# A change to a kernel

A Trainium2 kernel in Tile. Each change is traced through the code before it is run; then its result is given, and at the end why.

## The inputs

From the reference program:

~~~python
D_MODEL = 2048
BATCH = 1
SEQ = 256
DEPTH = 1
MEM_LEN = 256
RMS_EPS = 1e-6
DN_HEAD_DIM = 128
DN_WIDTH = D_MODEL // 2
DN_HEADS = DN_WIDTH // DN_HEAD_DIM
DN_CONV = 4
DN_CHUNK = 64
RW_HEAD_DIM = 64
RW_WIDTH = D_MODEL - DN_WIDTH
RW_HEADS = RW_WIDTH // RW_HEAD_DIM
RW_DECAY_LORA = 64
RW_AAA_LORA = 64
RW_GATE_LORA = 128
RW_GN_EPS = 64e-5
DN_COLS = 4 * DN_WIDTH + 2 * DN_HEADS
RW_COLS = 3 * RW_WIDTH + RW_DECAY_LORA + RW_AAA_LORA + RW_GATE_LORA
IN_COLS = DN_COLS + RW_COLS
XA_HEADS = 4
XA_HEAD_DIM = 128
XA_WIDTH = XA_HEADS * XA_HEAD_DIM
FFN_HIDDEN = 4 * D_MODEL
GROUP_WIDTH = 128
HEAD_DIM = 128
D_GMLP = D_MODEL // 4
D_SB = D_MODEL // 4
D_MIX = D_GMLP + D_SB
N_GMLP_GROUPS = D_GMLP // GROUP_WIDTH
N_SB_HEADS = D_SB // HEAD_DIM
N_MIX_GROUPS = D_MIX // GROUP_WIDTH
D_IN = 2 * D_GMLP + 3 * D_SB
SPLIT_POINTS = (D_GMLP, 2 * D_GMLP, 2 * D_GMLP + D_SB, 2 * D_GMLP + 2 * D_SB)
CHUNK = 128
Q_BLOCK = 128
N_GROUPS = 4
EXPERTS_PER_GROUP = 8
TOP_K = 2
def setup_inputs(seed=0):
    out = dict(first_inputs(seed))
    for name, value in second_inputs(seed + 1).items():
        if name != "x":
            out[name + "_2"] = value
    return out
def setup_inputs(seed=0):
    import zlib
    import numpy as np
    out = dict(_drawn_inputs(seed))
    spreads = {}
    factors = {'dn_norm_w': 4.649,
     'rw_w2': 8.0,
     'rw_a2': 3.218,
     'rw_k_k': 5.137,
     'rw_k_a': 4.595,
     'rw_ln_w': 5.496,
     'rw_ln_b': 6.326,
     'xa_norm_w': 8.0,
     'mem_norm_w': 8.0,
     'ffn_norm_w': 2.835,
     'norm1_g_2': 6.053,
     'gm_norm_g_2': 8.0,
     'gm_bs_2': 4.02,
     'q_norm_g_2': 8.0,
     'k_norm_g_2': 8.0,
     'out_norm_g_2': 5.765,
     'norm2_g_2': 4.299,
     'b_group_2': 8.0,
     'b_route_2': 8.0}
    for name, (base, spread) in spreads.items():
        noise = np.random.default_rng([zlib.crc32(name.encode()), seed]).standard_normal(out[name].shape)
        drawn = base * np.exp(spread * noise) if base else spread * noise
        out[name] = jnp.asarray(drawn.astype(out[name].dtype))
    for name, factor in factors.items():
        out[name] = (out[name] * factor).astype(out[name].dtype)
    return out
~~~

## The kernel

This version passes the check below. Parts that the changes do not touch are left out, as marked.

~~~python
from contextlib import ExitStack
import numpy as np
import concourse.bacc as bacc
import concourse.bass as bass
import concourse.tile as tile
from concourse import bass_utils, mybir
from concourse._compat import with_exitstack
F32 = mybir.dt.float32
F32R = mybir.dt.float32r
I32 = mybir.dt.int32
U32 = mybir.dt.uint32
AF = mybir.ActivationFunctionType
# ... lines 13 to 20 left out
def _units(w, cols=512, kc=4):
# ... lines 22 to 66 left out
    same = half[:, None] == half[None, :]
# ... lines 68 to 93 left out
    add("ebase", row(np.tile([64, 128, 192], 32)))
    CST["second"] = (first, off - first)
    return np.ascontiguousarray(np.concatenate(parts, axis=1))
def pack(i):
# ... lines 98 to 104 left out
    dn = lambda t, h: w[:, t * 1024 + h * 128: t * 1024 + h * 128 + 128]
# ... lines 106 to 109 left out
    cols = []
# ... lines 111 to 133 left out
    gu = np.concatenate([f("w_gate_2")[0], f("w_up_2")[0]], axis=2)
# ... lines 135 to 141 left out
class Prog:
    def __init__(self, ctx, tc, ins, out, dumps=None):
        self.ctx, self.tc, self.nc, self.ins, self.out = ctx, tc, tc.nc, ins, out
        self.dumps = dumps or {}
    def pool(self, name, bufs=1, space=None):
        kw = {"space": space} if space else {}
        return self.ctx.enter_context(self.tc.tile_pool(name=name, bufs=bufs, **kw))
    def c(self, name):
        if name in ("st", "inc"):
            return self.c("scm")[:, 128:192] if name == "st" else self.c("scm")[:, 192:256]
        o, n = CST[name]
        first = CST["second"][0]
        return self.cst2[:, o - first:o - first + n] if o >= first else self.cst[:, o:o + n]
# ... lines 155 to 157 left out
    def dump(self, name, ap):
        if name in self.dumps:
            self.nc.sync.dma_start(self.dumps[name], ap)
# ... lines 161 to 163 left out
        self.rawp = self.pool("raw", 3)
# ... lines 165 to 176 left out
        self.mxp = ctx.enter_context(self.tc.tile_pool(name="mx", bufs=1, space=PSUM))
        self.mxbufs = tags
        self.mxtag = next(iter(tags))
    def mx(self, tag=None):
        tag = tag or self.mxtag
        return self.mxp.tile([128, 512], F32, tag=tag, name="mx", bufs=self.mxbufs[tag])
    def acc(self):
        return self.accp.tile([128, 1024], F32, tag="acc", name="acc")
    def mm(self, out, lhsT, rhs, start=True, stop=True):
        return self.nc.tensor.matmul(out, lhsT=lhsT, rhs=rhs, start=start, stop=stop, skip_group_check=True)
# ... lines 187 to 195 left out
        for _ in range(3):
# ... lines 197 to 204 left out
    def wsplit(self, src, ncol):
        nc = self.nc
        nk = src.shape[1]
        r = self.rawp.tile([128, 2048], F32, tag="raw", name="raw")
        nc.sync.dma_start(r[:, :nk * ncol], src.rearrange("p a c -> p (a c)"))
        kper = 1024 // ncol if 1024 % ncol == 0 else 2
        for j in range(0, nk, kper):
# ... lines 212 to 214 left out
            rs = r[:, j * ncol:j * ncol + n]
# ... lines 216 to 219 left out
    def gemm_To(self, srcs, uh, ul, outs, widths):
        ncol = sum(widths)
        kg = srcs[0].shape[1]
        nk = kg * len(srcs)
        offs = [sum(widths[:j]) for j in range(len(widths))]
        for g, src in enumerate(srcs):
# ... lines 226 to 242 left out
        for g, src in enumerate(srcs):
# ... lines 244 to 261 left out
        for tb in range(2):
# ... lines 263 to 314 left out
        ps = self.mx()
# ... lines 316 to 334 left out
    def rw_small(self, acc):
        nc = self.nc
        P = self.rwp
        raw = P.tile([128, 3, 257], F32, tag="praw", name="praw", bufs=2)
# ... lines 339 to 368 left out
        self.bias = b
    def rw_unit(self, u, praw, oT):
        nc = self.nc
        P = self.rwp
# ... lines 373 to 384 left out
        ps = self.mx()
# ... lines 386 to 395 left out
        nc.scalar.activation(pi, cs, AF.Exp, bias=self.bias[:, 0:1], scale=EXPM05)
        px, pw = pwx[:, :, 0:64], pwx[:, :, 1:65]
        pc = pwx[:, :, 64:65]
        ps = self.mx()
# ... lines 400 to 405 left out
        kk = t1()
        nc.scalar.activation(kk, k, AF.Copy, scale=pc_("k_k"))
        sq = t1()
        nc.scalar.activation(sq, kk, AF.Square)
        ps = self.mx()
# ... lines 411 to 422 left out
        rk = t1()
        nc.vector.scalar_tensor_tensor(rk, r, self.rwc[:, 2, u:u + 1], k2, ALU.mult, ALU.mult)
        ps = self.mx()
# ... lines 426 to 429 left out
        for nm, src, sc in (("vt", v, 1.0), ("ktt", kt, 1.0), ("btt", bb, -1.0)):
# ... lines 431 to 490 left out
        ps = self.mx()
# ... lines 492 to 494 left out
        ps = self.mx()
        self.mm(ps[:, 0:256], self.c("hones"), sq)
        rs = t2()
        nc.scalar.activation(rs, ps[:, 0:256], AF.Ln, bias=self.bias[:, 1:2], scale=1.0 / 64.0)
        nc.scalar.activation(rs, rs, AF.Exp, scale=-0.5)
# ... lines 500 to 502 left out
        ps = self.mx()
        self.mm(ps[:, 0:256], lora[:, 1], self.sg)
        nc.vector.tensor_tensor(oT[:, 8 + u], y, ps[:, 0:256], ALU.mult)
    def dn_gates(self, acc):
        nc = self.nc
        P = self.dnp
        gT = P.tile([16, 256], F32, tag="sqq", name="gT", bufs=1)
        nc.scalar.copy(gT, acc[0:16, 0:256])
        ps = self.mx()
        for tb in range(2):
# ... lines 513 to 516 left out
        G = lambda tag: P.tile([128, 2, 8], F32, tag=tag, name=tag, bufs=1)
# ... lines 518 to 520 left out
        nc.scalar.activation(e, ax, AF.Exp, scale=-1.0)
        nc.scalar.activation(e, e, AF.Ln, bias=self.bias[:, 2:3])
# ... lines 523 to 530 left out
        ps = self.mx()
# ... lines 532 to 570 left out
    def dn_head(self, h, kq, vz, oT):
        nc = self.nc
        P = self.dnp
# ... lines 574 to 590 left out
        nc.scalar.activation(s2, yy, AF.Tanh, scale=0.5)
        nc.vector.scalar_tensor_tensor(s2, s2, 1.0, yy, ALU.add, ALU.mult)
        ps = self.mx()
        for j, src in ((0, 0), (1, 2)):
# ... lines 595 to 600 left out
        for tb in range(2):
# ... lines 602 to 605 left out
        for tb in range(2):
            self.mm(psq[:, tb:tb + 1], sq[:, tb * 128:tb * 128 + 128], self.ones[:, 0:1], start=(tb == 0))
        S = lambda tag: self.smp.tile([128, 2], F32, tag=tag, name=tag)
        xk, ik, rk2, sv, sn, skd = S("xk"), S("ik"), S("rk2"), S("sv"), S("sn"), S("skd")
        nc.vector.tensor_scalar(xk, kss, 4e-6, None, ALU.add)
        rk = self.rsqrt(xk, 2, "d")
# ... lines 612 to 619 left out
        for tb in range(2):
            nc.scalar.activation(vt[:, tb], p4[:, 1, tb], AF.Copy, scale=sv[:, tb:tb + 1])
            nc.vector.tensor_scalar(kd[:, tb], p4[:, 0, tb], skd[:, tb:tb + 1], None, ALU.mult)
        ps = self.mx()
# ... lines 624 to 628 left out
        at = P.tile([128, 2, 64], F32, tag="dat", name="dat")
        for tb in range(2):
# ... lines 631 to 636 left out
        for n in range(4):
# ... lines 638 to 640 left out
            if n:
# ... lines 642 to 647 left out
                nc.scalar.activation(t1[tr_], ps[tr_, 128:256], AF.Copy, scale=self.egc[tr_, tb, h:h + 1])
# ... lines 649 to 658 left out
            if n < 3:
                p2 = self.mx()
                self.mm(p2[:, 0:128], kd[tr_, tb], vn[tr_])
                ns = P.tile([128, 128], F32, tag="dst", name="dst")
                if n:
                    nc.vector.scalar_tensor_tensor(ns, st, self.egl[:, hf, tb, h:h + 1], p2[:, 0:128], ALU.mult, ALU.add)
                else:
                    nc.vector.tensor_copy(ns, p2[:, 0:128])
# ... lines 667 to 669 left out
        for tb in range(2):
            nc.scalar.activation(jk[:, tb], ot[:, tb], AF.Square, accum_out=oss[:, tb:tb + 1])
        fx = S("fx")
        nc.vector.scalar_tensor_tensor(fx, oss, 1.0 / 128.0, qs, ALU.mult, ALU.add)
        fr = self.rsqrt(fx, 2, "e")
        ps = self.mx()
        for tb in range(2):
            nc.scalar.activation(ot[:, tb], ot[:, tb], AF.Copy, scale=fr[:, tb:tb + 1])
            self.tr(ps[:, tb * 128:tb * 128 + 128], ot[:, tb])
        nc.vector.scalar_tensor_tensor(oT[:, h], ps[:, 0:256], self.dnw, zz, ALU.mult, ALU.mult)
    def load_rows(self):
        nc = self.nc
        self.dnrow = self.cp.tile([128, 16], F32, name="dnrow")
        nc.sync.dma_start(self.dnrow, self.ins["dnrow"].partition_broadcast(128).rearrange("p a c -> p (a c)"))
        self.dnw = self.cp.tile([128, 1], F32, name="dnw")
        nc.vector.tensor_scalar(self.dnw, self.p("dn_w"), 0.5, None, ALU.mult)
    def norm_T(self, src, w, uh, ul):
        nc = self.nc
        rs = self.rstd(src)
        for tb in range(2):
            for q in range(2):
                s = slice(q * 1024, q * 1024 + 1024)
                if q:
                    nc.scalar.activation(src[:, tb, s], src[:, tb, s], AF.Copy, scale=rs[:, tb:tb + 1])
                else:
                    nc.vector.tensor_scalar(src[:, tb, s], src[:, tb, s], rs[:, tb:tb + 1], None, ALU.mult)
        self.to_T([src[:, tb] for tb in range(2)], w, uh, ul)
    def mod_init(self):
# ... lines 698 to 700 left out
        nc.sync.dma_start(sc[:, 0], self.ins["c"])
        nc.scalar.activation(sc[:, 1], sc[:, 0], AF.Tanh, scale=0.5)
# ... lines 703 to 705 left out
    def mod_half(self, j):
# ... lines 707 to 709 left out
        nc.sync.dma_start(a[0:2], self.ins["bmod"][j])
        for k in range(16):
            w = self.modp.tile([128, 1024], F32, tag="mraw", name="mraw")
            nc.sync.dma_start(w, self.ins["wmod"][j, k])
            nc.vector.scalar_tensor_tensor(a, w, self.silc[:, k:k + 1], a, ALU.mult, ALU.add)
        for g in range(2):
# ... lines 716 to 719 left out
            nc.vector.tensor_reduce(self.modc[:, j // 2, o:o + 4], ps.rearrange("p (c x) -> p c x", c=4),
                                    mybir.AxisListType.X, ALU.add)
    def row_bcast(self, col, dst):
        nc = self.nc
        for g in range(4):
            ps = self.mx()
            for c in range(4):
                k = g * 4 + c
                self.mm(ps[:, c * 128:c * 128 + 128], col[:, k:k + 1].to_broadcast([128, 128]), self.ident, start=(c == 0))
            nc.vector.tensor_copy(dst[:, g * 512:g * 512 + 512], ps)
    def phase1(self):
        self.bp = self.pool("b16", 3)
        with ExitStack() as ctx:
            self.psum(ctx, 0, {"acc": 2, "rwa": 2, "rwb": 2, "dn": 2})
            self.smp = ctx.enter_context(self.tc.tile_pool(name="small1", bufs=3))
            self.rwp = ctx.enter_context(self.tc.tile_pool(name="rwp", bufs=1))
            self.dnp = ctx.enter_context(self.tc.tile_pool(name="dnp", bufs=2))
            return self.mixers()
    def mixers(self):
        nc = self.nc
        b16 = self.b16
        xt = b16()
        for tb in range(2):
            for q in range(2):
                nc.sync.dma_start(xt[:, tb, q * 1024:q * 1024 + 1024], self.ins["x"][tb * 128:tb * 128 + 128, q * 1024:q * 1024 + 1024])
# ... lines 745 to 747 left out
        uh, ul = r16(b16(F32R)), r16(b16(F32R))
        self.norm_T(xt, lambda c: self.p("mix_w", c), uh, ul)
        oT = r16(b16())
        acc, acg = self.mx("acc"), self.mx("dn")
        self.gemm_To([self.ins["win_s"][g] for g in range(4)], uh, ul, [acc[:, 0:256], acc[:, 256:512], acg[:16, 0:256]],
                     (128, 128, 16))
        self.mxtag = "dn"
        self.rw_small(acc)
        self.dn_gates(acg)
        rw, cur = [], None
        gemm = lambda q: self.gemm_T2([self.ins["win"][q, g] for g in range(2)], uh, ul)
        for u in range(8):
            while len(rw) < 3 * u + 3:
                acc = gemm(len(rw) // 2)
                for b in range(2):
# ... lines 763 to 765 left out
                    nc.scalar.copy(praw[:, len(rw) % 3, 1:257], acc[:, b * 256:b * 256 + 256])
                    rw.append(praw)
# ... lines 768 to 771 left out
    def b16(self, dt=F32):
        return self.bp.tile([128, 2, D], dt, tag="b16", name="b16")
    def cols(self, q):
        return slice(q * 512, q * 512 + 512)
    def final_piece(self, q):
        nc = self.nc
        for tb in range(2):
            hs = self.h[:, tb, self.cols(q)]
            nc.scalar.activation(self.mx(), hs, AF.Square, accum_out=self.ss1[:, tb, q:q + 1])
            nc.vector.tensor_tensor(hs, hs, self.wf[:, self.cols(q)], ALU.mult)
            nc.scalar.activation(self.mx(), hs, AF.Square, accum_out=self.ss2[:, tb, q:q + 1])
    def final_init(self):
        self.wf = self.row_slot()
        self.nc.sync.dma_start(self.wf, self.ins["wf"].partition_broadcast(128).rearrange("p a c -> p (a c)"))
        self.ss1 = self.smp.tile([128, 2, 4], F32, tag="ss1", name="ss1", bufs=1)
        self.ss2 = self.smp.tile([128, 2, 4], F32, tag="ss2", name="ss2", bufs=1)
    def add_h(self, acc, q, scale=None):
        nc = self.nc
        for tb in range(2):
            hs = self.h[:, tb, self.cols(q)]
            if scale is None:
                nc.vector.tensor_tensor(hs, acc[:, tb * 512:tb * 512 + 512], hs, ALU.add)
            else:
                nc.vector.scalar_tensor_tensor(hs, acc[:, tb * 512:tb * 512 + 512], scale[:, tb:tb + 1], hs, ALU.mult, ALU.add)
    def mem_kv(self):
# ... lines 797 to 804 left out
        for tb in range(2):
            t = self.rawp.tile([128, 2048], F32, tag="raw", name="raw")
            nc.sync.dma_start(t, self.ins["mem"][tb * 128:tb * 128 + 128])
            mt.append(t)
            self.sumsq(t, ss[:, tb])
        rs = self.rstd_from(ss)
        for tb in range(2):
            nc.scalar.activation(mt[tb], mt[tb], AF.Copy, scale=rs[:, tb:tb + 1])
        mh, ml = r16(self.b16(F32R)), r16(self.b16(F32R))
        self.to_T(mt, lambda c: self.p("mem_w", c), mh, ml)
        for j in range(2):
            acc = self.gemm_T2([self.ins["wk"][j, g] for g in range(2)], mh, ml)
            nc.scalar.copy(self.kT[:, 2 * j:2 * j + 2], acc.rearrange("p (h t) -> p h t", h=2))
        accs = [self.mx(), self.mx()]
        self.gemm_No([self.ins["wv"][g] for g in range(4)], mh, ml, accs)
        for tb in range(2):
            nc.scalar.copy(self.vm[:, tb], accs[tb])
    def xattn(self):
        nc = self.nc
        r16 = lambda a: a.rearrange("p b (k t) -> p (b k) t", t=256)
        with ExitStack() as ctx:
            P = ctx.enter_context(self.tc.tile_pool(name="xa", bufs=2))
            uh, ul = r16(self.b16(F32R)), r16(self.b16(F32R))
            self.to_T([self.h[:, 0], self.h[:, 1]], lambda c: self.p("xa_w", c), uh, ul)
            rs = self.rstd(self.h)
            sc = self.smp.tile([128, 2], F32, tag="xsc", name="xsc")
            nc.vector.tensor_scalar(sc, rs, 128.0 ** -0.5, None, ALU.mult)
            nsc = self.smp.tile([128, 2], F32, tag="xnsc", name="xnsc")
            nc.vector.tensor_scalar(nsc, sc, -1.0, None, ALU.mult)
            acc = self.gemm_T([self.ins["wq"][g] for g in range(4)], uh, ul)
            qT = P.tile([128, 4, 256], F32, tag="qT", name="qT", bufs=1)
            nc.scalar.copy(qT, acc.rearrange("p (h t) -> p h t", h=4))
            xh = P.tile([128, 4, 256], F32R, tag="xh", name="xh", bufs=1)
            xl = P.tile([128, 4, 256], F32R, tag="xl", name="xl", bufs=1)
            for h in range(4):
# ... lines 840 to 842 left out
                S = lambda tag: self.smp.tile([128, 2], F32, tag=tag, name=tag)
                mxv, nb, sm, ri = S("xmx"), S("xnb"), S("xsm"), S("xri")
                nc.vector.tensor_reduce(mxv, ps.rearrange("p (b m) -> p b m", b=2), mybir.AxisListType.X, ALU.max)
                nc.vector.tensor_tensor(nb, mxv, nsc, ALU.mult)
                pr = P.tile([128, 2, 256], F32, tag="pr", name="pr")
                for tb in range(2):
                    nc.scalar.activation(pr[:, tb], ps[:, tb * 256:tb * 256 + 256], AF.Exp, bias=nb[:, tb:tb + 1],
                                         scale=sc[:, tb:tb + 1], accum_out=sm[:, tb:tb + 1])
                nc.vector.reciprocal(ri, sm)
                for tb in range(2):
                    nc.vector.tensor_scalar(pr[:, tb], pr[:, tb], ri[:, tb:tb + 1], None, ALU.mult)
                ps = self.mx()
                for mb in range(2):
                    for tb in range(2):
                        self.tr(ps[:, mb * 256 + tb * 128:mb * 256 + tb * 128 + 128], pr[:, tb, mb * 128:mb * 128 + 128])
# ... lines 858 to 862 left out
                self.hilo(ps[:, 0:256], xh[:, h], xl[:, h])
            for q in range(4):
                acc = self.gemm_N([self.ins["wo"][q, 0]], xh, xl)
                self.add_h(acc, q)
    def ffn(self, extra):
        nc = self.nc
        r16 = lambda a: a.rearrange("p b (k t) -> p (b k) t", t=256)
        with ExitStack() as ctx:
            P = ctx.enter_context(self.tc.tile_pool(name="ffn", bufs=2))
            uh, ul = r16(self.b16(F32R)), r16(self.b16(F32R))
            self.to_T([self.h[:, 0], self.h[:, 1]], lambda c: self.p("ffn_w", c), uh, ul)
            rs = self.rstd(self.h)
            r2 = self.smp.tile([128, 2], F32, tag="r2", name="r2")
            nc.vector.tensor_tensor(r2, rs, rs, ALU.mult)
            def first(g):
                xh = P.tile([128, 8, 256], F32R, tag="fh", name="fh")
                xl = P.tile([128, 8, 256], F32R, tag="fl", name="fl")
                for j in range(2):
                    acc = self.gemm_T([self.ins["w1"][g * 2 + j, k] for k in range(4)], uh, ul)
                    for b in range(2):
# ... lines 883 to 888 left out
                        nc.scalar.copy(xh[:, s], y)
                        nc.vector.tensor_tensor(xl[:, s], y, xh[:, s], ALU.subtract)
                return xh, xl
            def second(g, xh, xl):
                for q in range(4):
                    acc = self.gemm_N([self.ins["w2"][q, g * 2 + k] for k in range(2)], xh, xl)
# ... lines 895 to 898 left out
            cur = first(0)
            for g in range(8):
                nxt = first(g + 1) if g < 7 else None
                for _ in range(2):
                    if extra:
                        extra.pop(0)()
                second(g, *cur)
                cur = nxt
    def later(self):
        self.psum(self.ctx, 2, {"mx": 2, "mg": 1, "lg": 1})
# ... lines 909 to 911 left out
    def phase2(self, oT):
# ... lines 913 to 915 left out
        for tb in range(2):
            nc.sync.dma_start(self.h[:, tb], self.ins["x"][tb * 128:tb * 128 + 128])
        oh, ol = r16(self.b16(F32R)), r16(self.b16(F32R))
        for g in range(8):
            s = slice(g * 2, g * 2 + 2)
            self.hilo(oT[:, s], oh[:, s], ol[:, s])
        for q in range(4):
            acc = self.gemm_N([self.ins["wout"][q, g] for g in range(4)], oh, ol)
            self.add_h(acc, q)
        self.dump("h1", self.h)
        self.xattn()
        self.dump("h2", self.h)
        self.mod_init()
        with ExitStack() as ctx:
            self.modp = ctx.enter_context(self.tc.tile_pool(name="modp", bufs=2))
            self.ffn([lambda j=j: self.mod_half(j) for j in range(12)])
        self.dump("h3", self.h)
        self.dump("modc", self.modc)
    def to_T_ab(self, xn, a, b, uh, ul, pool):
        nc = self.nc
        for c in range(16):
# ... lines 937 to 941 left out
            nc.scalar.copy(uh[:, c, :], f)
            nc.vector.tensor_tensor(ul[:, c, :], f, uh[:, c, :], ALU.subtract)
    def rms_T(self, x, pool):
# ... lines 945 to 948 left out
        for j in range(2):
# ... lines 950 to 952 left out
            nc.scalar.activation(r[:, s], ps, AF.Ln, scale=1.0 / 128.0, bias=self.eps)
        nc.scalar.activation(r, r, AF.Exp, scale=-0.5)
# ... lines 955 to 957 left out
    def ab(self, scale, g, name):
        a = self.smp.tile([128, 16], F32, tag=name, name=name, bufs=1)
        self.nc.vector.scalar_tensor_tensor(a, scale, 1.0, g, ALU.add, ALU.mult)
        return a
    def c2(self):
# ... lines 963 to 966 left out
        nc.sync.dma_start(self.cst2, self.ins["cst"][:, first:first + n])
        self.eps = self.c2p.tile([128, 1], F32, name="eps")
        nc.vector.memset(self.eps, 1e-6)
    def block2(self):
# ... lines 971 to 974 left out
        with ExitStack() as ctx:
            P = ctx.enter_context(self.tc.tile_pool(name="b2", bufs=1))
            gmw = P.tile([128, 4, 128], F32, name="gmw")
            nc.sync.dma_start(gmw, self.ins["gmw"])
            gmb = P.tile([128, 4, 128], F32, name="gmb")
            nc.sync.dma_start(gmb.rearrange("p g t -> p (g t)"), self.ins["gmb"].partition_broadcast(128).rearrange("p a c -> p (a c)"))
            nc.gpsimd.tensor_tensor(gmw, gmw, self.c("le").unsqueeze(1).to_broadcast([128, 4, 128]), ALU.mult)
            X = mybir.AxisListType.X
            rf = self.rstd_from(self.ss1)
            s = self.smp.tile([128, 2], F32, tag="s2", name="s2")
            nc.vector.tensor_reduce(s, self.ss2, X, ALU.add)
# ... lines 986 to 992 left out
            xn = self.b16()
            for q in range(4):
                c = self.cols(q)
                nc.scalar.activation(xn[:, 0, c], h[:, 0, c], AF.Copy, scale=rr[:, 0:1])
                nc.vector.tensor_scalar(xn[:, 1, c], h[:, 1, c], rr[:, 1:2], None, ALU.mult)
            uh, ul = r16(self.b16(F32R)), r16(self.b16(F32R))
            self.to_T_ab(xn, self.ab(self.modc[:, 1], self.p("n1_g"), "A1"), self.modc[:, 0], uh, ul, P)
            for tb in range(2):
                nc.scalar.activation(h[:, tb], h[:, tb], AF.Copy, scale=rf[:, tb:tb + 1])
            self.dump("x2", h)
            g1 = self.row_slot()
            self.row_bcast(self.modc[:, 2], g1)
            w = lambda q: [self.ins["win2"][q, g] for g in range(4)]
# ... lines 1006 to 1015 left out
            def product(j, yh, yl):
                for q in range(4):
                    acc = self.gemm_N([self.ins["wout2"][q, j]], yh, yl)
                    for tb in range(2):
                        t = P.tile([128, 512], F32, tag="xg", name="xg", bufs=2)
                        nc.vector.tensor_tensor(t, acc[:, tb * 512:tb * 512 + 512], g1[:, self.cols(q)], ALU.mult)
                        hs = h[:, tb, self.cols(q)]
# ... lines 1023 to 1029 left out
            for j, (name, gcol) in enumerate((("qn", qs), ("kn", self.p("kg")))):
# ... lines 1031 to 1036 left out
                qk.append(t)
# ... lines 1038 to 1040 left out
            nc.scalar.copy(vb, acc.rearrange("p (b x) -> p b x", b=2))
# ... lines 1042 to 1045 left out
            ltm = self.c("lt").unsqueeze(1).unsqueeze(1).to_broadcast([128, 4, 2, 128])
            dg = lambda a: a.rearrange("p h (c t) -> p h c t", c=3)[:, :, 0:3:2]
            for hd in range(4):
# ... lines 1049 to 1051 left out
                nc.scalar.copy(z[:, hd], ps[:, 0:384])
            nc.vector.scalar_tensor_tensor(fl(e), fl(z), -1.0, fl(z), ALU.mult, ALU.max)
            nc.scalar.activation(fl(e), fl(e), AF.Exp, scale=-1.0)
            nc.scalar.activation(fl(e), fl(e), AF.Ln, bias=self.bias[:, 2:3])
            nc.vector.scalar_tensor_tensor(fl(nl), fl(z), 0.0, fl(e), ALU.max, ALU.add)
            nc.vector.tensor_tensor(dg(nl), dg(nl), ltm, ALU.mult)
            nc.vector.scalar_tensor_tensor(fl(z), fl(z), 0.0, fl(e), ALU.min, ALU.subtract)
            for hd in range(4):
# ... lines 1060 to 1064 left out
                nc.vector.tensor_tensor(z[:, hd], z[:, hd], ps[:, 0:384], ALU.subtract)
            nc.scalar.activation(fl(z), fl(z), AF.Exp)
            nc.vector.tensor_tensor(dg(z), dg(z), ltm, ALU.mult)
            for hd in range(4):
# ... lines 1069 to 1071 left out
                nc.scalar.copy(yb[:, hd], ps[:, 0:256])
            yb = finish(1, yb, ("qn", "kn"))
            self.mxtag = "mg"
# ... lines 1075 to 1085 left out
            nc.vector.tensor_reduce(vs, sq, X, ALU.add)
            nc.vector.tensor_scalar(vs, vs, 1.0 / 128.0, 1e-6, ALU.mult, ALU.add)
            vr = self.rsqrt(vs, 8)
            nc.vector.tensor_tensor(va, va, vr.unsqueeze(2).to_broadcast([128, 8, 128]), ALU.mult)
            for g in range(4):
                ps = self.mx()
                for tb in range(2):
                    self.mm(ps[:, tb * 128:tb * 128 + 128], va[:, tb * 4 + g], gmw[:, g], start=(tb == 0))
                t = P.tile([128, 2, 128], F32, tag="gt", name="gt", bufs=2)
                nc.vector.scalar_tensor_tensor(t, ps[:, 0:256].rearrange("p (b x) -> p b x", b=2), self.p("gng", g),
                                               gmb[:, g].unsqueeze(1).to_broadcast([128, 2, 128]), ALU.mult, ALU.add)
# ... lines 1097 to 1104 stand in the diff
        self.A2 = self.ab(self.modc[:, 4], self.p("n2_g"), "A2")
        self.B2 = self.modc[:, 3]
        wr = R.tile([128, 16, 36], F32, name="wr")
        nc.sync.dma_start(wr, self.ins["wgr"])
        self.wrh = R.tile([128, 16, 36], F32R, name="wrh")
        self.wrl = R.tile([128, 16, 36], F32R, name="wrl")
        self.hilo(wr, self.wrh, self.wrl)
        br = R.tile([128, 36], F32, name="br")
        nc.sync.dma_start(br, self.ins["bgr"].partition_broadcast(128).rearrange("p a c -> p (a c)"))
        ps = self.mx()
        for c in range(16):
            self.mm(ps[:, 0:36], self.B2[:, c:c + 1].to_broadcast([128, 128]), wr[:, c], start=(c == 0), stop=(c == 15))
        self.crow = self.smp.tile([128, 36], F32, tag="crow", name="crow", bufs=1)
        nc.vector.tensor_tensor(self.crow, ps[:, 0:36], br, ALU.add)
        self.ss1 = self.smp.tile([128, 2, 4], F32, tag="ss1", name="ss1", bufs=1)
        self.lg = self.mx("lg")
        self.rp = R
    def route_piece(self, q):
# ... lines 1123 to 1129 stand in the diff
            fl = self.rp.tile([128, 256], F32R, tag="hml", name="hml", bufs=2)
            nc.scalar.activation(fh, ps[:, :256], AF.Copy, scale=self.A2[:, c:c + 1])
            nc.vector.scalar_tensor_tensor(fl, ps[:, :256], self.A2[:, c:c + 1], fh, ALU.mult, ALU.subtract)
            for i, (a, b) in enumerate(((self.wrh, fh), (self.wrh, fl), (self.wrl, fh))):
                self.mm(self.lg[0:36, 0:256], a[:, c], b, start=(c == 0 and i == 0), stop=(c == 15 and i == 2))
        for tb in range(2):
            nc.scalar.activation(self.mx(), h[:, tb, self.cols(q)], AF.Square, accum_out=self.ss1[:, tb, q:q + 1])
        if q == 3:
# ... lines 1138 to 1142 left out
            self.rs = self.rstd_from(self.ss1)
            self.L = self.smp.tile([128, 2, 36], F32, tag="L", name="L", bufs=1)
            for tb in range(2):
                nc.vector.scalar_tensor_tensor(self.L[:, tb], ps[:, tb * 36:tb * 36 + 36], self.rs[:, tb:tb + 1], self.crow,
                                               ALU.mult, ALU.add)
    def route(self, P):
        nc = self.nc
        h = self.h
        X = mybir.AxisListType.X
# ... lines 1152 to 1158 stand in the diff
            G, E = L[:, :, 0:4], L[:, :, 4:36].rearrange("p b (g e) -> p b g e", g=4)
            desc = self.c("desc")
            def first_max(v, n, name):
                m, q, mq, oh = t(name + "m", 2), t(name + "q", 2, n), t(name + "x", 2), t(name + "o", 2, n)
                nc.vector.tensor_reduce(m, v, X, ALU.max)
                nc.vector.tensor_tensor(q, v, e2(m, n), ALU.is_equal)
                nc.vector.tensor_tensor(q, q, b2(desc[:, 8 - n:8], n), ALU.mult)
                nc.vector.tensor_reduce(mq, q, X, ALU.max)
                nc.vector.tensor_tensor(oh, q, e2(mq, n), ALU.is_equal)
                return m, oh
            mg, og = first_max(G, 4, "g")
            pg = t("pg", 2)
            ex = t("ex", 2, 4)
            nc.vector.tensor_tensor(ex, G, e2(mg, 4), ALU.subtract)
            nc.scalar.activation(ex, ex, AF.Exp)
            nc.vector.tensor_reduce(pg, ex, X, ALU.add)
            nc.vector.reciprocal(pg, pg)
            ogb = og.unsqueeze(3).to_broadcast([128, 2, 4, 8])
# ... lines 1177 to 1179 left out
            for tb in range(2):
                nc.vector.tensor_reduce(es[:, tb], em[:, tb].rearrange("p g e -> p e g"), X, ALU.add)
# ... lines 1182 to 1186 left out
            nc.vector.tensor_tensor(w2, m2, m1, ALU.subtract)
# ... lines 1188 to 1197 left out
            S = t("S", 2, 4, 8)
            self.W = P.tile([128, 2, 32], F32, name="W")
            W4 = self.W.rearrange("p b (g e) -> p b g e", g=4)
            gb = lambda a: a.unsqueeze(2).to_broadcast([128, 2, 4, 8])
            nc.vector.tensor_tensor(S, ogb, gb(s8), ALU.mult)
            nc.vector.tensor_tensor(W4, ogb, gb(v8), ALU.mult)
            S2 = S.rearrange("p b g e -> p b (g e)")
            ps = self.mx()
            self.mm(ps[:, 0:64], self.c("lt"), S2.rearrange("p b e -> p (b e)"))
            self.mm(ps[:, 32:64], self.ones, S2[:, 0], start=False)
            for tb in range(2):
                self.mm(ps[:, 64:96], self.ones, S2[:, tb], start=False)
# ... lines 1210 to 1256 stand in the diff
                for tb in range(2):
                    for a in (self.xh, self.xl):
                        self.mm(ps[:, kk * 256:kk * 256 + n], a[:, tb, k * 128:k * 128 + 128], oh[:, tb], start=first)
# ... lines 1260 to 1291 stand in the diff
        nc.vector.scalar_tensor_tensor(th[:n], th[:n], 1.0, ps[:n, 0:256], ALU.add, ALU.mult)
        a = P.tile([128, 256], F32, tag="ea", name="ea", bufs=2)
        nc.vector.scalar_tensor_tensor(a[:n], th[:n], sw[:n], ps[:n, 256:512], ALU.mult, ALU.mult)
        p3 = self.mx()
        for fc in range(2):
# ... lines 1297 to 1316 stand in the diff
                c = (half * 2 + q) * 512
                qs = slice(q * 512, q * 512 + 512)
                y = P.tile([128, 512], F32, tag="ey", name="ey", bufs=2)
                nc.vector.tensor_tensor(y[:n], acc[:n, qs], self.g2row[:n, c:c + 512], ALU.mult)
                nc.scalar.copy(yh[:n, qs], y[:n])
                nc.vector.tensor_tensor(yl[:n, qs], y[:n], yh[:n, qs], ALU.subtract)
                for tb in range(2):
# ... lines 1324 to 1327 left out
                    nc.vector.tensor_tensor(hs, hs, p4, ALU.add)
    def onehot(self, P, quad):
        oh = P.tile([128, 2, 256], F32R, tag="oh", name="oh", bufs=2)
        for tb in range(2):
            self.nc.vector.tensor_tensor(
                oh[:, tb].rearrange("p (e j) -> p e j", j=64),
# ... lines 1334 to 1394 stand in the diff
        self.phase2(oT)
        self.block2()
        self.moe()
        for tb in range(2):
            for q in range(4):
                self.nc.sync.dma_start(self.out[tb * 128:tb * 128 + 128, self.cols(q)], self.h[:, tb, self.cols(q)])
@with_exitstack
def block_pair_kernel(ctx: ExitStack, tc: tile.TileContext, out, ins):
    Prog(ctx, tc, ins, out).run()
def kernel(**inputs):
    arrays = pack(inputs)
    nc = bacc.Bacc("TRN2", target_bir_lowering=False, num_devices=1)
    ins = {k: nc.dram_tensor(k, v.shape, mybir.dt.from_np(v.dtype), kind="ExternalInput").ap() for k, v in arrays.items()}
    out = nc.dram_tensor("out", (T, D), F32, kind="ExternalOutput").ap()
    with tile.TileContext(nc) as tc:
        block_pair_kernel(tc, out, ins)
    r = bass_utils.run_bass_kernel_spmd(nc, [arrays], core_ids=[0])
    return r.results[0]["out"].reshape(1, T, D)
~~~

## The check

Each version is built for the chip and then run in the instruction-level simulator with its race detector on. The run must end, and the outputs must be finite and agree with the reference within bounds. A version can fail by a data race, a semaphore race, a deadlock, NaN or inf, wrong values, a read of memory that it has not written, or a refusal by the build. The simulator fills memory that was never written with NaN and refuses most reads of bytes that still belong to an earlier tile. Tile gives a tile its slot at its first write; tiles of one tag take their slots in the order in which the code first writes them, while other ready work may be reordered; a deadlock over slots is found when the kernel is built.

## Change 1, to the kernel above

~~~diff
--- before.py
+++ after.py
@@ -1097,8 +1097,11 @@
                 nc.vector.tensor_tensor(ya[:, g], t.rearrange("p b x -> p (b x)"), ua[:, g], ALU.mult)
             self.log_exp_tables()
             ya = finish(0, ya, ("yh", "yl"))
+            self.weights_init()
+            self.load_ahead(2)
             self.route_init(P)
             product(0, *ya)
+            self.load_ahead(5)
             self.dump("x3", h)
     def route_init(self, R):
         nc = self.nc
@@ -1123,7 +1126,7 @@
         nc = self.nc
         h = self.h
         for c in range(4 * q, 4 * q + 4):
-            ps = self.mx()
+            ps = self.mx("mx" if c % 3 else "mg")
             for tb in range(2):
                 self.tr(ps[:, tb * 128:tb * 128 + 128], h[:, tb, c * 128:c * 128 + 128])
             fh = self.rp.tile([128, 256], F32R, tag="hmh", name="hmh", bufs=2)
@@ -1152,7 +1155,6 @@
         with ExitStack() as ctx:
             R = ctx.enter_context(self.tc.tile_pool(name="route", bufs=1))
             t = lambda name, *shape: R.tile([128] + list(shape), F32, tag=name, name=name)
-            xh, xl = self.b16(F32R), self.b16(F32R)
             b2 = lambda a, n: a.unsqueeze(1).to_broadcast([128, 2, n])
             e2 = lambda a, n: a.unsqueeze(2).to_broadcast([128, 2, n])
             L = self.L
@@ -1210,47 +1212,37 @@
             self.rm = P.tile([128, 2, 32], F32, name="rm")
             nc.vector.scalar_tensor_tensor(self.rm, ps[:, 0:64].rearrange("p (b e) -> p b e", b=2), 1.0, S2, ALU.add, ALU.mult)
             nc.vector.tensor_scalar(self.rm, self.rm, -1.0, None, ALU.add)
-            for q in range(4):
-                for tb in range(2):
-                    c = self.cols(q)
-                    nc.scalar.activation(xh[:, tb, c], h[:, tb, c], AF.Copy, scale=self.rs[:, tb:tb + 1])
-                    nc.vector.scalar_tensor_tensor(xl[:, tb, c], h[:, tb, c], self.rs[:, tb:tb + 1], xh[:, tb, c],
-                                                   ALU.mult, ALU.subtract)
-            cnt = t("cnt", 32)
-            nc.vector.tensor_copy(cnt, ps[:, 64:96])
-            has = t("has", 96)
-            nc.vector.tensor_tensor(has.rearrange("p (e b) -> p e b", b=3), cnt.unsqueeze(2).to_broadcast([128, 32, 3]),
-                                    self.c("ethr").unsqueeze(1).to_broadcast([128, 32, 3]), ALU.is_gt)
-            cur = has
-            for k in range(7):
-                d = 1 << k
-                nx = t(f"cum{k % 2}", 96)
-                nc.vector.tensor_copy(nx[:, 0:d], cur[:, 0:d])
-                nc.vector.tensor_tensor(nx[:, d:96], cur[:, d:96], cur[:, 0:96 - d], ALU.add)
-                cur = nx
-            self.nov = P.tile([128, 1], I32, name="nov")
-            nc.vector.tensor_copy(self.nov, cur[:, 95:96])
-            pos = t("pos", 96)
-            nc.vector.tensor_tensor(pos, cur, has, ALU.subtract)
-            hit = t("hit", 8, 96)
-            bx = lambda a: a.unsqueeze(1).to_broadcast([128, 8, 96])
-            nc.vector.tensor_tensor(hit, bx(pos), self.c("iota")[:, 0:8].unsqueeze(2).to_broadcast([128, 8, 96]), ALU.is_equal)
-            nc.vector.tensor_tensor(hit, hit, bx(has), ALU.mult)
-            self.otab = P.tile([128, 2, 8], F32, name="otab")
-            hv = t("hv", 8, 96)
-            for j, nm in enumerate(("eidx", "ebase")):
-                nc.vector.tensor_tensor(hv, hit, bx(self.c(nm)), ALU.mult)
-                nc.vector.tensor_reduce(self.otab[:, j], hv, X, ALU.add)
-            self.ojt = P.tile([128, 1], F32, name="ojt")
-            nc.vector.memset(self.ojt, 0.0)
-        self.xh, self.xl = xh, xl
-        self.dump("W", self.W)
-        self.dump("otab", self.otab)
+            self.cnt = P.tile([128, 32], F32, name="cnt")
+            nc.vector.tensor_copy(self.cnt, ps[:, 64:96])
+    def overflow_table(self, P, S):
+        nc = self.nc
+        t = lambda name: P.tile([128, 96], F32, tag=name, name=name)
+        has = t("has")
+        nc.vector.tensor_tensor(has.rearrange("p (e b) -> p e b", b=3), self.cnt.unsqueeze(2).to_broadcast([128, 32, 3]),
+                                self.c("ethr").unsqueeze(1).to_broadcast([128, 32, 3]), ALU.is_gt)
+        cur = has
+        for k in range(7):
+            d = 1 << k
+            nx = S.tile([128, 96], F32, tag="eth", name="cum", bufs=2)
+            nc.vector.tensor_copy(nx[:, 0:d], cur[:, 0:d])
+            nc.vector.tensor_tensor(nx[:, d:96], cur[:, d:96], cur[:, 0:96 - d], ALU.add)
+            cur = nx
+        pos = t("pos")
+        nc.vector.tensor_tensor(pos, cur, has, ALU.subtract)
+        nm1 = P.tile([128, 1], F32, name="nm1")
+        nc.vector.tensor_scalar(nm1, cur[:, 95:96], -1.0, 0.0, ALU.add, ALU.max)
+        self.nov = P.tile([128, 1], I32, name="nov")
+        nc.vector.tensor_copy(self.nov, nm1)
+        self.ojt = P.tile([128, 1], F32, name="ojt")
+        nc.vector.memset(self.ojt, 0.0)
+        self.ohas, self.opos = has, pos
     def gather(self, P, oh, n):
         nc = self.nc
-        xs = self.b16().rearrange("p b (k t) -> p (b k) t", t=256)
+        out = []
         for j in range(8):
-            ps = self.mx()
+            if j % 2 == 0:
+                out.append(P.tile([128, 4, 256], F32, tag="xs", name="xs", bufs=6))
+            ps = self.mx("mx" if j % 3 else "mg")
             for kk in range(2):
                 k = j * 2 + kk
                 first = kk == 0
@@ -1260,32 +1252,28 @@
                         first = False
             for kk in range(2):
                 k = j * 2 + kk
-                nc.scalar.activation(xs[:, k, 0:n], ps[:, kk * 256:kk * 256 + n], AF.Identity,
+                nc.scalar.activation(out[-1][:, k % 4, 0:n], ps[:, kk * 256:kk * 256 + n], AF.Identity,
                                      scale=self.A2[:, k:k + 1], bias=self.B2[:, k:k + 1])
-        return xs
-    def experts(self, P, srcs, xs, o, oh, wt, ring):
-        nc = self.nc
-        n = 64 * len(srcs)
+        return out
+    def experts(self, P, ne, gu, dn, xs, o, oh, wt):
+        nc = self.nc
+        n = 64 * ne
         ps = self.mx()
         for kg in range(4):
-            ws = []
-            for gu, _ in srcs:
-                w = ring()
-                nc.sync.dma_start(w, gu(kg).rearrange("p a c -> p (a c)"))
-                ws.append(w)
+            ws = [gu(kg) for _ in range(ne)]
             for kk in range(4):
                 for e, w in enumerate(ws):
-                    self.mm(ps[64 * e:64 * e + 64], xs[:, kg * 4 + kk, o + 64 * e:o + 64 * e + 64], w[:, kk * 512:kk * 512 + 512],
+                    self.mm(ps[64 * e:64 * e + 64], xs[kg][:, kk, o + 64 * e:o + 64 * e + 64], w[:, kk * 512:kk * 512 + 512],
                             start=(kg == 0 and kk == 0), stop=(kg == 3 and kk == 3))
         ot = P.tile([128, 256], F32R, tag="oht", name="oht", bufs=2)
         p2 = self.mx()
         for tb in range(2):
             self.tr(p2[:n, tb * 128:tb * 128 + 128], oh[:, tb].bitcast(F32))
         for tb in range(2):
-            self.mm(p2[:n, 256:256 + len(srcs)], oh[:, tb].bitcast(F32), wt(tb), start=False)
+            self.mm(p2[:n, 256:256 + ne], oh[:, tb].bitcast(F32), wt(tb), start=False)
         nc.scalar.copy(ot[:n], p2[:n, 0:256])
         sw = self.smp.tile([128, 1], F32, tag="slw", name="slw")
-        for e in range(len(srcs)):
+        for e in range(ne):
             nc.vector.tensor_scalar(sw[64 * e:64 * e + 64], p2[64 * e:64 * e + 64, 256 + e:257 + e], 0.5, None, ALU.mult)
         th = P.tile([128, 256], F32, tag="eth", name="eth", bufs=2)
         nc.scalar.activation(th[:n], ps[:n, 0:256], AF.Tanh, scale=0.5)
@@ -1297,20 +1285,15 @@
             self.tr(p3[:, fc * 128:fc * 128 + n], a[:n, fc * 128:fc * 128 + 128])
         at = P.tile([128, 2, 128], F32, tag="eat", name="eat", bufs=2)
         nc.vector.tensor_copy(at[:, :, :n], p3[:, 0:256].rearrange("p (f s) -> p f s", f=2)[:, :, :n])
-        wd = []
-        for fc in range(2):
-            for _, dn in srcs:
-                w = ring()
-                nc.sync.dma_start(w, dn(fc))
-                wd.append(w)
+        wd = [dn(fc) for fc in range(2) for _ in range(ne)]
         for half in range(2):
             acc = self.acc()
             for fc in range(2):
                 for q in range(2):
                     c = (half * 2 + q) * 512
-                    for e in range(len(srcs)):
+                    for e in range(ne):
                         self.mm(acc[64 * e:64 * e + 64, q * 512:q * 512 + 512], at[:, fc, 64 * e:64 * e + 64],
-                                wd[fc * len(srcs) + e][:, c:c + 512], start=(fc == 0), stop=(fc == 1))
+                                wd[fc * ne + e][:, c:c + 512], start=(fc == 0), stop=(fc == 1))
             yh = self.hlp.tile([128, 1024], F32R, tag="wh", name="yh")
             yl = self.hlp.tile([128, 1024], F32R, tag="wl", name="yl")
             for q in range(2):
@@ -1334,61 +1317,112 @@
                 self.rm[:, tb, quad * 4:quad * 4 + 4].unsqueeze(2).to_broadcast([128, 4, 64]),
                 self.c("iota").unsqueeze(1).to_broadcast([128, 4, 64]), ALU.is_equal)
         return oh
+    def rows_hilo(self, P):
+        nc = self.nc
+        self.xh, self.xl = self.b16(F32R), self.b16(F32R)
+        for q in range(4):
+            for tb in range(2):
+                c = self.cols(q)
+                f = P.tile([128, 512], F32, tag="ey", name="xf", bufs=2)
+                nc.scalar.activation(f, self.h[:, tb, c], AF.Copy, scale=self.rs[:, tb:tb + 1])
+                nc.scalar.copy(self.xh[:, tb, c], f)
+                nc.gpsimd.tensor_tensor(self.xl[:, tb, c], f, self.xh[:, tb, c], ALU.subtract)
+    def weights_init(self):
+        self.loads = []
+        for p in range(16):
+            for kg in range(4):
+                for e in (2 * p, 2 * p + 1):
+                    self.loads.append(self.ins["wgu"][e, kg].rearrange("p a c -> p (a c)"))
+            for fc in range(2):
+                for e in (2 * p, 2 * p + 1):
+                    self.loads.append(self.ins["wd"][e, fc])
+        self.loaded = []
+        self.slot = 0
+    def slot_tile(self, P):
+        k = self.slot % 9
+        self.slot += 1
+        if k < 2:
+            if k == 0:
+                self.pair = self.b16()
+            return self.pair[:, k]
+        if k < 5:
+            return self.rawp.tile([128, 2048], F32, tag="raw", name="raw")
+        return P.tile([128, 2048], F32, tag="mw", name="mw", bufs=4)
+    def load_ahead(self, n, P=None):
+        while len(self.loaded) < min(n, len(self.loads)):
+            w = self.slot_tile(P)
+            self.nc.sync.dma_start(w, self.loads[len(self.loaded)])
+            self.loaded.append(w)
     def moe(self):
         nc = self.nc
         with ExitStack() as ctx:
             self.mxtag = "mx"
+            K = ctx.enter_context(self.tc.tile_pool(name="kept", bufs=1))
+            self.route(K)
+            P = ctx.enter_context(self.tc.tile_pool(name="moe", bufs=1))
+            self.load_ahead(9, P)
+            self.rows_hilo(P)
+            oh = self.onehot(P, 0)
+            xs = self.gather(P, oh, 256)
             self.g2row = self.row_slot()
             self.row_bcast(self.modc[:, 5], self.g2row)
-            self.route(ctx.enter_context(self.tc.tile_pool(name="kept", bufs=1)))
-            P = ctx.enter_context(self.tc.tile_pool(name="moe", bufs=1))
-            state = [0]
-            def ring():
-                state[0] += 1
-                if state[0] % 10 < 3:
-                    return self.rawp.tile([128, 2048], F32, tag="raw", name="raw")
-                return P.tile([128, 2048], F32, tag="mw", name="mw", bufs=7)
-            self.overflow(P, ring)
-            src = lambda e: (lambda kg: self.ins["wgu"][e, kg], lambda fc: self.ins["wd"][e, fc])
+            used = [0]
+            def taken(*_):
+                used[0] += 1
+                self.load_ahead(used[0] + 9, P)
+                return self.loaded[used[0] - 1]
             for quad in range(8):
-                oh = self.onehot(P, quad)
-                xs = self.gather(P, oh, 256)
                 for pr in range(2):
                     p = quad * 2 + pr
-                    self.experts(P, [src(2 * p), src(2 * p + 1)], xs, pr * 128, oh[:, :, pr * 128:pr * 128 + 128],
-                                 lambda tb: self.W[:, tb, 2 * p:2 * p + 2], ring)
-    def overflow(self, P, ring):
+                    if pr and quad < 7:
+                        oh2 = self.onehot(P, quad + 1)
+                        xs2 = self.gather(P, oh2, 256)
+                    self.experts(P, 2, taken, taken, xs, pr * 128, oh[:, :, pr * 128:pr * 128 + 128],
+                                 lambda tb: self.W[:, tb, 2 * p:2 * p + 2])
+                oh, xs = oh2, xs2
+            self.overflow_table(K, P)
+            self.extra(P)
+            n = nc.values_load(self.nov[0:1, 0:1], min_val=0, max_val=7)
+            with self.tc.For_i(0, n, 1):
+                self.extra(P)
+    def extra(self, P):
         nc = self.nc
         X = mybir.AxisListType.X
-        n = nc.values_load(self.nov[0:1, 0:1], min_val=0, max_val=8)
-        with self.tc.For_i(0, n, 1) as i:
-            t = lambda name, *shape: P.tile([128] + list(shape), F32, tag=name, name=name)
-            sel = t("osel", 8)
-            nc.vector.tensor_tensor(sel, self.c("iota")[:, 0:8], self.ojt.to_broadcast([128, 8]), ALU.is_equal)
-            nc.vector.tensor_scalar(self.ojt, self.ojt, 1.0, None, ALU.add)
-            v = t("oval", 2, 8)
-            nc.vector.tensor_tensor(v, self.otab, sel.unsqueeze(1).to_broadcast([128, 2, 8]), ALU.mult)
-            eb = t("oeb", 2)
-            nc.vector.tensor_reduce(eb, v, X, ALU.add)
-            ei = P.tile([128, 1], I32, name="oei")
-            nc.vector.tensor_copy(ei, eb[:, 0:1])
-            oe = t("ooe", 32)
-            nc.vector.tensor_tensor(oe, self.c("iota")[:, 0:32], eb[:, 0:1].to_broadcast([128, 32]), ALU.is_equal)
-            pick = t("opick", 2, 32)
-            oeb = oe.unsqueeze(1).to_broadcast([128, 2, 32])
-            rk, wk = t("ork", 2), t("owk", 2)
-            for a, r in ((self.rm, rk), (self.W, wk)):
-                nc.vector.tensor_tensor(pick, a, oeb, ALU.mult)
-                nc.vector.tensor_reduce(r, pick, X, ALU.add)
-            nc.vector.tensor_tensor(rk, rk, eb[:, 1:2].to_broadcast([128, 2]), ALU.subtract)
-            oh = P.tile([128, 2, 64], F32R, name="ooh")
-            nc.vector.tensor_tensor(oh, self.c("iota").unsqueeze(1).to_broadcast([128, 2, 64]),
-                                    rk.unsqueeze(2).to_broadcast([128, 2, 64]), ALU.is_equal)
-            xs = self.gather(P, oh, 64)
-            e = nc.values_load(ei[0:1, 0:1], engines=(mybir.EngineType.SP,), min_val=0, max_val=31)
-            gu = lambda kg: self.ins["wgu"][bass.ds(e, 1), kg].rearrange("o p a c -> (o p) a c")
-            dn = lambda fc: self.ins["wd"][bass.ds(e, 1), fc].rearrange("o p c -> (o p) c")
-            self.experts(P, [(gu, dn)], xs, 0, oh, lambda tb: wk[:, tb:tb + 1], ring)
+        t = lambda name, *shape: P.tile([128] + list(shape), F32, tag=name, name=name)
+        hit, eb = t("ohit", 96), t("oeb", 2)
+        hv = P.tile([128, 2, 96], F32, tag="eth", name="ohv", bufs=2)
+        live1 = t("olive1", 1)
+        nc.vector.scalar_tensor_tensor(hit, self.opos, self.ojt, self.ohas, ALU.is_equal, ALU.mult)
+        nc.vector.tensor_scalar(self.ojt, self.ojt, 1.0, None, ALU.add)
+        for j, nm in enumerate(("eidx", "ebase")):
+            nc.vector.tensor_tensor(hv[:, j], hit, self.c(nm), ALU.mult)
+        nc.vector.tensor_reduce(eb, hv, X, ALU.add)
+        nc.vector.tensor_reduce(live1, hit, X, ALU.add)
+        ei = P.tile([128, 1], I32, name="oei")
+        nc.vector.tensor_copy(ei, eb[:, 0:1])
+        oe = t("ooe", 32)
+        nc.vector.tensor_tensor(oe, self.c("iota")[:, 0:32], eb[:, 0:1].to_broadcast([128, 32]), ALU.is_equal)
+        pick = t("opick", 2, 32)
+        oeb = oe.unsqueeze(1).to_broadcast([128, 2, 32])
+        rk, wk = t("ork", 2), t("owk", 2)
+        for a, r in ((self.rm, rk), (self.W, wk)):
+            nc.vector.tensor_tensor(pick, a, oeb, ALU.mult)
+            nc.vector.tensor_reduce(r, pick, X, ALU.add)
+        nc.vector.tensor_tensor(rk, rk, eb[:, 1:2].to_broadcast([128, 2]), ALU.subtract)
+        nc.vector.tensor_scalar(rk, rk, 1.0, live1, ALU.add, ALU.mult)
+        nc.vector.tensor_scalar(rk, rk, -1.0, None, ALU.add)
+        oh = P.tile([128, 2, 64], F32R, name="ooh")
+        nc.vector.tensor_tensor(oh, self.c("iota").unsqueeze(1).to_broadcast([128, 2, 64]),
+                                rk.unsqueeze(2).to_broadcast([128, 2, 64]), ALU.is_equal)
+        xs = self.gather(P, oh, 64)
+        e = nc.values_load(ei[0:1, 0:1], engines=(mybir.EngineType.SP,), min_val=0, max_val=31)
+        def load(src):
+            w = self.slot_tile(P)
+            nc.sync.dma_start(w, src)
+            return w
+        gu = lambda kg: load(self.ins["wgu"][bass.ds(e, 1), kg].rearrange("o p a c -> (o p) (a c)"))
+        dn = lambda fc: load(self.ins["wd"][bass.ds(e, 1), fc].rearrange("o p c -> (o p) c"))
+        self.experts(P, 1, gu, dn, xs, 0, oh, lambda tb: wk[:, tb:tb + 1])
     def run(self):
         self.setup()
         oT = self.phase1()
~~~

### Trace

1. The hunks in order.
   - block2 tail: adds `self.weights_init()`, `self.load_ahead(2)` before `route_init`, and `self.load_ahead(5)` after `product(0, *ya)`. These touch tags `b16` and `raw`.
   - `route_piece`: the PSUM tile becomes `self.mx("mx" if c % 3 else "mg")`.
   - `route`: drops its `xh, xl`, the overflow table and the dumps; keeps `cnt` in pool `kept`.
   - `overflow_table`: new; `has`, `pos`, `nm1`, `nov`, `ojt` in `kept`, running sums under tag `eth` (2 bufs).
   - `gather`: output becomes four `[128, 4, 256]` tiles, tag `xs`, `bufs=6`; PSUM tiles alternate over `mx` and `mg`.
   - `experts`: takes weights through callables and indexes `xs[kg]`.
   - `rows_hilo`, `weights_init`, `slot_tile`, `load_ahead`: new; a nine-slot weight rotation over `b16`, `raw` and `mw` (4 bufs).
   - `moe`: reordered; the gather for the next quad is issued inside `pr == 1`, before that pair's `experts`.
   - `extra`: replaces the `overflow` body; one fixed call plus the loop.

2. Early loads. Does `load_ahead(2)` work with `P=None`? `slot` 0 and 1 give k = 0, 1, which use `self.b16()` and `self.pair[:, 1]`. `load_ahead(5)` gives k = 2, 3, 4, the `raw` tag, after the `raw` tiles of product. P is first needed at k = 5, and `load_ahead(9, P)` in `moe` supplies it. The b16 tiles printed in block2 are `xn`, `uh`, `ul`; some block2 lines are left out, so their last reads are not all visible. On the printed lines nothing later than the loads needs those three.

3. The b16 count in `moe`. The tag has 3 bufs by `self.pool("b16", 3)`. Held: the first pair, `xh`, `xl`. The next pair starts at load 9 and waits for the matmuls that read loads 0 and 1. The first call of `taken` does `load_ahead(10, P)`, which traces load 9 before the matmul on load 0. That matmul does not depend on load 9, so the wait resolves once loads 0 and 1 have been used. `rows_hilo` writes `xh`, `xl` before the second pair, which is consistent with the first-write order.

4. Weight order. Per pair `weights_init` lists kg = 0..3 with e = 2p, 2p+1 (8 entries), then fc = 0, 1 with both experts (4 entries). `experts` takes two per kg and `wd = [dn(fc) for fc in range(2) for _ in range(ne)]`, so the orders agree. The total is 16 × 12 = 192; the last `taken` asks for 201 and `min(n, len(self.loads))` stops it at 192.

5. Space. `mw` falls from 7 × 8 KiB to 4 × 8 KiB, minus 24 KiB; `xs` adds 6 × 4 KiB = 24 KiB. `kept` and the `extra` tiles grow by about 1.2 KB net of `otab`, `osel` and `oval`. The total cannot be formed because pools are left out.

6. PSUM tags in `gather`, by hand. `later` gives `{"mx": 2, "mg": 1, "lg": 1}`. For j = 0..7 the tags are mg, mx, mx, mg, mx, mx, mg, mx. Tile `xs[i]` is made at even j and receives j = 2i and 2i+1. Each PSUM tile is released only after the two `nc.scalar.activation(out[-1][:, k % 4, 0:n], ps[...])` instructions that read it.

7. First gather (quad 0). It takes four of the six `xs` slots, A0..A3. All activations can write at once, so `mx` and `mg` rotate. Two `xs` slots remain free.

8. Pair 0 of quad 0. `experts` reads A0..A3 in `xs[kg][:, kk, o + 64 * e:...]` with o = 0. These reads do not end the tiles' lives, because pair 1 of the same quad reads them again with o = 128.

9. Pair 1 of quad 0. The code runs `oh2 = self.onehot(P, 1)`, which fits the second `oh` buffer, then `xs2 = self.gather(P, oh2, 256)`, and only then `experts(...)` on the old `xs`. The new tiles are B0..B3. B0 (j = 0, 1) and B1 (j = 2, 3) take the two free slots. B2 (j = 4, 5) needs a slot of A0..A3. Can one be released before the gather ends?

10. The last reader of A0 is the kg = 0 matmul of `experts` for pair 1. It writes `ps = self.mx()`; `moe` set `self.mxtag = "mx"`, so this is a tile of tag `mx`. Its first write follows those of the gather's `mx` tiles j = 1, 2, 4, 5, 7 in code order.

11. Scheduling may move ready work forward, so suppose PE runs as far as it can. The `mx` tiles of j = 1 and 2 are drained into B0 and B1. The `mx` tiles of j = 4 and j = 5 are then written and occupy both buffers. Their activations write B2, which has no slot. The `mx` tile of j = 7 must be first written before the experts' `ps`, and it needs a buffer held by j = 4 or j = 5. The experts' `ps` therefore cannot be first written, its matmuls cannot start, and A0 is not released.

12. The cycle written out: B2's first write waits for A0's release; A0's release waits for the pair 1 kg = 0 matmul; that matmul waits for its `mx` tile; that tile comes behind j = 7's, which waits for the `mx` buffers of j = 4 and j = 5; those wait for the activations into B2. The `mg` tag gives no way out: j = 6 takes its single buffer, and j = 7 and the experts are bound to `mx`. A different engine order does not help, since each link is a slot or data dependency. With `bufs=6` against 4 + 4 live tiles, this closes for every schedule.

13. Could releasing part of A0 help? `xs` is a list of four separate tiles, and each is read for both pairs, so none is free before pair 1 starts. Could pair 0's end free anything? No, by step 8. The finding stands.

14. Remaining places. `rows_hilo` uses `nc.gpsimd.tensor_tensor` on SBUF operands only, in keeping with the Trainium skill page on PSUM, which bars GpSimd from PSUM. `self.rs` is written at q == 3 of `route_piece`. `cur` and `nx` alternate in two `eth` buffers and each old sum dies after its successor is written. `nm1 = max(count - 1, 0)` matches one fixed `extra` plus the loop. With no overflow, `live1` = 0 makes `rk` = -1, so the one-hot is empty.

15. In `extra`, the `hit` operation takes `self.opos`, scalar `self.ojt` and `self.ohas`, all in SBUF and all written by `overflow_table` before the call. At `quad == 7`, `oh, xs = oh2, xs2` merely rebinds old names, which are not read afterwards.

16. Weighing: the slot cycle at quad 0, pair 1 is certain on the printed lines and is met while the kernel is built, where deadlocks over slots are found. The small space growth is only a possibility. The forecast is a deadlock between the `xs` slots and the `mx` PSUM buffers.

Verdict before the run: it deadlocks (chance of passing: 6 in 100).

### Result

The version deadlocked.

~~~text
DeadlockException: Deadlock detected!
Tile oh_20793 (needed by I-20794, InstTensorTensor from kernel.py::1315) is waiting for a slot of tag 'oh' (without tag= or offset=, a tile's tag is its name) of pool 'moe' (bufs=2); all of that tag's slots are held by oh_20141, oh_20406.
Tile xs_20455 (needed by I-20465, InstActivation from kernel.py::1255) is waiting for a slot of tag 'xs' (without tag= or offset=, a tile's tag is its name) of pool 'moe' (bufs=6); all of that tag's slots are held by xs_20144, xs_20167, xs_20190, xs_20213, xs_20409, xs_20432.
Tile mx_20490 (needed by I-20491, InstMatmult from kernel.py::186) is waiting for a slot of tag 'mx' (without tag= or offset=, a tile's tag is its name) of pool 'mx' (bufs=2); all of that tag's slots are held by mx_20456, mx_20467.
Tile raw_20502 (needed by I-20503, InstDMACopy from kernel.py::1354) is waiting for a slot of tag 'raw' (without tag= or offset=, a tile's tag is its name) of pool 'raw' (bufs=3); all of that tag's slots are held by raw_20275, raw_20285, raw_20334.
Tile mw_20514 (needed by I-20515, InstDMACopy from kernel.py::1354) is waiting for a slot of tag 'mw' (without tag= or offset=, a tile's tag is its name) of pool 'moe' (bufs=4); all of that tag's slots are held by mw_20287, mw_20297, mw_20299, mw_20329.
Tile b16_20538 (needed by I-20539, InstDMACopy from kernel.py::1354) is waiting for a slot of tag 'b16' (without tag= or offset=, a tile's tag is its name) of pool 'b16' (bufs=3); all of that tag's slots are held by b16_20107, b16_20108, b16_20331.
If the tiles on a line above must be live at the same time, raise bufs= for their tag or give some of them another tag.
  line 1443, in kernel: with tile.TileContext(nc) as tc:
~~~

## Trying a fix

Step 12 found it. xs_20455 is the B2 that waits behind six held xs slots; mx_20490 is j = 7's tile, with mx_20456 and mx_20467 holding j = 4 and 5. Only the gather's first half may precede pair 1's experts.

~~~diff
--- before.py
+++ after.py
@@ -1237,8 +1237,8 @@
         nc.vector.memset(self.ojt, 0.0)
         self.ohas, self.opos = has, pos
-    def gather(self, P, oh, n):
+    def gather(self, P, oh, n, js=range(8)):
         nc = self.nc
         out = []
-        for j in range(8):
+        for j in js:
             if j % 2 == 0:
                 out.append(P.tile([128, 4, 256], F32, tag="xs", name="xs", bufs=6))
@@ -1377,7 +1377,9 @@
                     if pr and quad < 7:
                         oh2 = self.onehot(P, quad + 1)
-                        xs2 = self.gather(P, oh2, 256)
+                        xs2 = self.gather(P, oh2, 256, range(4))
                     self.experts(P, 2, taken, taken, xs, pr * 128, oh[:, :, pr * 128:pr * 128 + 128],
                                  lambda tb: self.W[:, tb, 2 * p:2 * p + 2])
+                    if pr and quad < 7:
+                        xs2 += self.gather(P, oh2, 256, range(4, 8))
                 oh, xs = oh2, xs2
             self.overflow_table(K, P)
~~~

B0 and B1 take the two free slots, so their PSUM tiles drain and pair 1's matmuls can release A0 to A3; B2 and B3 follow in code order. Four live plus two early tiles fit bufs=6, and both oh tiles fit their two slots. No space is added, unlike bufs=8, which costs 8 KiB. The remaining risk is a second fault in the nine-slot weight rotation, the loop around extra or a left-out line. Chance of passing: 77 in 100.

The patched version passed the check.

The run confirms that halving the early gather ends the slot cycle; the patched version was not run on a chip. It cures the fault for the check and gives up tracing the last four of a gather's eight steps ahead of pair 1's `experts`. "Only the gather's first half may precede" is too strong: j = 4 could also precede.

## Why change 1 failed

The rule is Tile's slot order, and the message shows it at work: a slot comes free only after its tile's last reader, and tiles of one tag are first written in code order. A gather traced ahead of the readers it waits for must therefore not hold, while it waits, every buffer of a tag that those readers need. Before the change, `moe` called `gather` for a quad after both `experts` calls of the previous quad, so the PSUM tiles of those readers came first in the tag `mx`.

On a chip. The build stops while the instructions are being ordered, so no program exists and nothing reaches a chip.

The trace in hindsight. The trace's forecast of a deadlock was right, and steps 9 to 12 decided it. Step 2 rested on left-out block2 lines, and step 5 could not form the space total. The patched version passed with the early loads and the pool sizes unchanged, so both held in the check. The weight tiles that waited in the message were followers: the nine-slot rotation of steps 3 and 4 was not altered, and the run showed no second fault.

To carry over. When a change issues the next block's gather before the last use of the current one, count the tiles of that tag that stay live through that last use, and check whether the last use needs a buffer of another tag queued behind the gather's own.
